# A change to a kernel

A Trainium2 kernel in raw Bass. Each change is traced through the code before it is run; then its result is given, and at the end why.

## The inputs

From the reference program:

~~~python
D_MODEL = 2048
BATCH = 1
SEQ = 256
DEPTH = 1
GLA_HEADS = 4
GLA_DK = (D_MODEL // 2) // GLA_HEADS
GLA_DV = D_MODEL // GLA_HEADS
GLA_GATE_RANK = 16
GLA_GATE_NORMALIZER = 16.0
GLA_CHUNK = 64
MLA_HEADS = 16
MLA_Q_RANK = D_MODEL // 4
MLA_KV_RANK = 512
MLA_NOPE = 128
MLA_ROPE = 64
MLA_V = 128
ROPE_THETA = 10000.0
Q_BLOCK = 128
FFN_HIDDEN = ((8 * D_MODEL // 3 + 255) // 256) * 256
NORM_EPS = 1e-6
N_MOD = 6
IN_WIDTHS = (GLA_HEADS * GLA_DK, GLA_HEADS * GLA_DK, GLA_HEADS * GLA_DV, GLA_HEADS * GLA_DV,
             GLA_GATE_RANK, MLA_Q_RANK, MLA_KV_RANK, MLA_ROPE, D_MODEL, D_MODEL)
IN_TOTAL = sum(IN_WIDTHS)
DEPTH_2 = 2
MEM_LEN = 256
HEAD_DIM = 128
MIX_W = D_MODEL
MEM_HEADS = 4
MEM_W = MEM_HEADS * HEAD_DIM
POOL_W = MIX_W - MEM_W
POOL_WINDOWS = (2, 4, 8, 16)
POOL_GROUPS = len(POOL_WINDOWS)
POOL_GC = POOL_W // POOL_GROUPS
NSA_W = MIX_W - MEM_W
NSA_HEADS = NSA_W // HEAD_DIM
NSA_KV_HEADS = 4
NSA_GROUP = NSA_HEADS // NSA_KV_HEADS
CMP_LEN = 32
def setup_inputs(seed=0):
    out = dict(first_inputs(seed))
    for name, value in second_inputs(seed + 1).items():
        if name != "x":
            out[name + "_2"] = value
    return out
def setup_inputs(seed=0):
    import zlib
    import numpy as np
    out = dict(_drawn_inputs(seed))
    spreads = {}
    factors = {'norm_mix_g': 8.0,
     'gla_onorm_g': 8.0,
     'mla_q_norm_g': 8.0,
     'mla_kv_norm_g': 8.0,
     'norm_ffn_g': 8.0,
     'mem_norm_g_2': 8.0,
     'a_pool_scale_2': 2.737,
     'kv_norm_g_2': 8.0,
     'cmp_pe_2': 4.339}
    for name, (base, spread) in spreads.items():
        noise = np.random.default_rng([zlib.crc32(name.encode()), seed]).standard_normal(out[name].shape)
        drawn = base * np.exp(spread * noise) if base else spread * noise
        out[name] = __import__('jax').numpy.asarray(drawn.astype(out[name].dtype))
    for name, factor in factors.items():
        out[name] = (out[name] * factor).astype(out[name].dtype)
    return out
~~~

## The kernel

This version passes the check below. Parts that the changes do not touch are left out, as marked.

~~~python
import math
from contextlib import ExitStack
import numpy as np
import concourse.bass as bass
from concourse import mybir
F32 = mybir.dt.float32
F32R = mybir.dt.float32r
I32 = mybir.dt.int32
ALU = mybir.AluOpType
ACT = mybir.ActivationFunctionType
AX = mybir.AxisListType
P = 128
S = 256
TT = S // P
D = 2048
DC = D // P
NT = 512
BLK = NT // P
# ... lines 19 to 21 left out
MLA_H, NOPE, ROPE, QR, KVR = 16, 128, 64, 512, 512
HALF_H = MLA_H // 2
FFN = 5632
FFN_PARTS = (6, 5)
MEM_H, HD = 4, 128
POOL_W, POOL_G, POOL_GC = 1536, 4, 384
NSA_H, NSA_G = 12, 4
CMP_LEN, CMP_STRIDE, CMP_HID = 32, 16, 256
NCMP = (S - CMP_LEN) // CMP_STRIDE + 1
# ... lines 31 to 50 left out
GLA_SLOTS = LEVELS + 1
# ... lines 52 to 65 left out
        at, w = CONST[name]
# ... lines 67 to 99 left out
    def __init__(self, name, tiles, kp, kc=4, width=NT, split=True, mode="T", dmas=1, rider=False):
        self.name, self.tiles, self.kp, self.kc, self.width = name, tiles, kp, kc, width
        self.split, self.mode, self.dmas, self.rider = split, mode, dmas, rider
# ... lines 103 to 106 left out
        self.body, self.turns = (b, tiles // b) if tiles % b == 0 and (b * kp) % 4 == 0 and mode != "A" else (tiles, 1)
# ... lines 108 to 135 left out
G = {}
# ... lines 137 to 155 left out
    _g.p1, _g.t1 = _p, _t
# ... lines 157 to 159 left out
    G[_g.name] = _g
# ... lines 161 to 195 left out
class Steps:
    def __init__(self, eng, sem):
        self.eng, self.sem, self.n = eng, sem, 0
    def wait(self, ins):
        self.n += 1
        ins.then_inc(self.sem, 1)
        self.eng.wait_ge(self.sem, self.n)
def program(nc, A, out):
    with ExitStack() as ctx:
# ... lines 205 to 208 left out
        KB = 1024
        RAW, WHI, WLO, XB, HB, OB, BIG, SMALL = (k * KB for k in (0, 32, 48, 64, 80, 112, 144, 192))
        def at(name, off, shape, dt=F32):
            return nc.alloc_sbuf_tensor_at(name, shape, dt, offset=base + off)
# ... lines 213 to 218 left out
        o_hi = at("o_hi", OB, [P, DC, S], F32R)
        o_lo = at("o_lo", OB + 16 * KB, [P, DC, S], F32R)
# ... lines 221 to 243 left out
        gate_b = at("gate_b", BIG, [P, DC, S])
        cq = at("cq", OB, [P, BLK, S])
        ckv = at("ckv", OB + 4 * KB, [P, BLK, S])
        cq_hi = at("cq_hi", BIG + 32 * KB, [P, BLK, S], F32R)
        cq_lo = at("cq_lo", BIG + 36 * KB, [P, BLK, S], F32R)
        ckv_hi = at("ckv_hi", BIG + 40 * KB, [P, BLK, S], F32R)
        ckv_lo = at("ckv_lo", BIG + 44 * KB, [P, BLK, S], F32R)
        mla_q = at("mla_q", HB, [P, HALF_H, S])
# ... lines 252 to 257 stand in the diff
        o_tmp = at("o_tmp", OB, [P, 2, BLK * S])
        h_tmp = at("h_tmp", HB, [P, BLK * S])
        sw_hi = at("sw_hi", BIG, [P, 24, S], F32R)
        sw_lo = at("sw_lo", BIG + 24 * KB, [P, 24, S], F32R)
        u_t = at("u_t", BIG, [P, 12, S])
        pool_hi = at("pool_hi", BIG + 12 * KB, [P, 12, S], F32R)
        pool_lo = at("pool_lo", BIG + 24 * KB, [P, 12, S], F32R)
        silu_z = at("silu_z", BIG + 36 * KB, [P, 12, S])
        run_a = at("run_a", OB, [P, 12, S])
        run_b = at("run_b", OB + 12 * KB, [P, 12, S])
        mem_q = at("mem_q", BIG, [P, MEM_H, S])
        mem_z = at("mem_z", BIG + 4 * KB, [P, MEM_H, S])
        pool_tmp = at("pool_tmp", BIG + 8 * KB, [P, 3 * S])
        mem_k = at("mem_k", HB + 8 * KB, [P, MEM_H, S])
        mem_v = at("mem_v", HB + 12 * KB, [P, TT, NT])
        kc = at("kc", BIG, [P, NSA_G, S])
# ... lines 274 to 278 left out
        nsa_q = at("nsa_q", BIG + 24 * KB, [P, NSA_H, S])
        z_pe = at("z_pe", OB, [P, CMP_LEN, NSA_G * NCMP])
        hidden = at("hidden", OB + 8 * KB, [P, 2, NSA_G * NCMP])
        k_cmp = at("k_cmp", OB + 16 * KB + 13 * KB, [P, NSA_G * NCMP])
        v_cmp = at("v_cmp", OB + 16 * KB + 14 * KB, [NCMP, NSA_G * HD])
        out_rows = at("out_rows", BIG, [P, TT, D])
        small = [SMALL]
        def keep(name, shape, dt=F32):
            off = small[0]
            small[0] += (4 * int(np.prod(shape[1:])) + 31) // 32 * 32
            assert base + small[0] <= nc.sbuf_usable_end, small[0]
            return at(name, off, shape, dt)
        const = keep("const", [P, CONST_W])
        cols = keep("cols", [P, VEC_W])
        mod = keep("mod", [P, 6 * DC])
        gain_eff = keep("gain_eff", [P, 2, DC])
        c_act = keep("c_act", [P, DC])
        rope_cos = keep("rope_cos", [P, S])
# ... lines 297 to 307 stand in the diff
        tile_ps = [ctx.enter_context(nc.psum_tensor(f"tile_ps{i}", [P, 1024], F32)) for i in range(2)]
        misc_ps = [ctx.enter_context(nc.psum_tensor(f"misc_ps{i}", [P, 1024], F32)) for i in range(2)]
        bank = [misc_ps[i // 2][:, (i % 2) * 512:(i % 2 + 1) * 512] for i in range(4)]
        def cst(name):
            a, w = CONST[name]
            return const[:, a:a + w]
        def vec(name, i=0, n=1):
# ... lines 315 to 321 stand in the diff
        SCRATCH, SOURCE, DEST, GAIN = {}, {}, {}, {}
        SHIFT = {"mix": mod[:, 0:DC], "ffn": mod[:, 3 * DC:4 * DC]}
        for name_, scr, src_, dst_, gain_ in (
                ("mem0", b_scr, mem_t[:], H_OUT, vec("mem_norm_g_2", 0, DC)),
                ("mem1", b_scr, mem_t[:], H_OUT, vec("mem_norm_g_2", DC, DC)),
# ... lines 327 to 342 left out
        piece_done = sem("piece_done")
# ... lines 344 to 351 left out
        ld_pos, ld_gla, ld_gk = sem("ld_pos"), sem("ld_gla"), sem("ld_gk")
# ... lines 353 to 358 left out
        tab_arg, tab_ready = sem("tab_arg"), sem("tab_ready")
# ... lines 360 to 363 left out
        at_s, at_masked, at_max, at_exp = sem("at_s"), sem("at_masked"), sem("at_max"), sem("at_exp")
        at_p, at_t, at_pt, at_o, at_fin = (sem(f"at_{n}") for n in ("p", "t", "pt", "o", "fin"))
# ... lines 366 to 381 left out
        def ffn_cols(part):
            first = sum(FFN_PARTS[:part]) * NT
            return lambda i, tb, g, q: ffn_in[:, 4 * q:4 * q + 4,
                                              bass.ds(i * (g.body // 2 * NT) + first + tb // 2 * NT + tb % 2 * FFN, NT)]
        def ffn_rows(part):
            c0 = sum(FFN_PARTS[:part]) * BLK
            def src(i, tb, g, q):
# ... lines 389 to 393 left out
        SRC = {"mem_k0": plain(mem_kv[0], 0), "mem_v0": plain(mem_kv[0], NT),
# ... lines 395 to 413 left out
        for hf in range(2):
# ... lines 415 to 437 left out
        def tile_is_done(eng, g, i, tb):
            eng.wait_ge(piece_done, g.p0 + (tb + 1) * g.kp + per(i, g.body * g.kp))
        def last_taken(eng, g, i, tb):
            t = g.t0 + tb - 1
            eng.wait_ge(taken[t % 2], t // 2 + 1 + per(i, g.body // 2))
        def ring(g, tb, q):
            return g.r0 + tb * g.slots + q * (g.slots // g.kp)
        def ring_ada(g, tb, q):
# ... lines 446 to 487 stand in the diff
        U0, FIN0 = {}, {}
        n_u = n_f = 0
        for name, us in UNITS.items():
            U0[name], FIN0[name] = n_u, n_f
            n_u += len(us)
            n_f += sum(u["last"] for u in us)
            UNITS[name] = us
        block = ctx.enter_context(nc.Block())
        @block.sync
        def _(sp):
            x_in, mem_in = A["x"][0], A["mem_2"][0]
            sp.dma_start(const[:], A["const"]).then_inc(ld_const, 16)
            n_vec = 0
            for name, (at0, w) in VECTORS.items():
                v = A[name]
# ... lines 503 to 530 left out
            def load(name):
                g = G[name]
                for i, _ in turns(sp, g):
                    for tb in range(g.body):
                        for q in range(g.kp):
# ... lines 536 to 540 left out
                            src = SRC[name](i, tb, g, q)
# ... lines 542 to 554 left out
            def mem_kv_load(i, name, after):
                sp.wait_ge(piece_done, G[after].p1)
                if i == 0:
                    sp.wait_ge(st_mkv, 64)
                sp.dma_start(mem_k[:].rearrange("p h n -> p (h n)"), mem_store[i][:, 0]).then_inc(ld_mkv, 16)
                sp.dma_start(mem_v[:].rearrange("p t n -> p (t n)"), mem_store[i][:, 1]).then_inc(ld_mkv, 16)
# ... lines 561 to 567 left out
            sp.dma_start(gla_const[:].rearrange("p a b c -> p (a b c)"), A["gla_const"]).then_inc(ld_gla, 16)
            sp.dma_start(gk_w[:], A["gla_gk_w"][0]).then_inc(ld_gk, 16)
            sp.dma_start(gk_b[:], A["gla_gk_b"]).then_inc(ld_gk, 16)
# ... lines 571 to 580 left out
            for name in ("pool_out", "nsa_kc", "nsa_vc", "nsa_ks", "nsa_vs", "nsa_kw", "nsa_vw",
                         "cmp_k1", "cmp_k2", "cmp_v1", "cmp_v2", "nsa_q", "nsa_gl", "nsa_zq", "nsa_qm", "nsa_zm"):
# ... lines 583 to 585 left out
            for tt in range(TT):
# ... lines 587 to 590 left out
            sp.wait_ge(st_mkv, 64)
        @block.gpsimd
        def _(pool):
            for i, name in enumerate(("positions", "positions_2")):
                if i:
                    all_taken(pool, G["mem_v1"])
# ... lines 597 to 604 stand in the diff
                return nc.tensor.matmul(o, l, r, start=start, stop=stop, skip_group_check=True)
            def product(name, x_hi, x_lo=None, ready=()):
                g = G[name]
                for s_, v_ in ready:
                    pe.wait_ge(s_, v_)
                for i, _ in turns(pe, g):
                    for tb in range(g.body):
# ... lines 612 to 615 left out
                        for q in range(g.kp):
# ... lines 617 to 627 left out
                            for c in range(g.kc):
                                k = q * g.kc + c
                                begin, end = k == 0, k == g.kp * g.kc - 1
                                for a, (wi, xx) in enumerate(passes):
                                    first, final = begin and a == 0, end and a == len(passes) - 1
# ... lines 633 to 649 left out
                            last.then_inc(piece_done, 1)
# ... lines 651 to 661 left out
            def norm(name):
                n = N[name]
                for j in range(n.n // 2):
# ... lines 665 to 667 left out
                    for e in range(2):
                        last = mm(bank[0][:, 0:S], ones, SCRATCH[name][0][:, j % 2, e * S:(e + 1) * S],
                                  j == 0 and e == 0, j == n.n // 2 - 1 and e == 1)
                    last.then_inc(nm_acc, 1)
            def rotate(name, rot, chunks):
                for j, t in enumerate(chunks):
                    k = ROPE0[name] + j
                    if k >= 2:
                        pe.wait_ge(rp_done, k - 1)
                    mm(bank[1 + k % 2][:, 0:t.shape[-1]], rot, t, True, True).then_inc(rp_rot, 1)
            def attention(name):
                us, u0, f0 = UNITS[name], U0[name], FIN0[name]
# ... lines 680 to 710 stand in the diff
            pe.wait_ge(ld_vec, 16 * N_VEC_DMA)
            for t in range(3):
                n = min(P, VEC_W - t * P)
                last = nc.tensor.transpose(bank[0][:, t * P:t * P + n], vec_rows[0:n, t, :], ident[0:n, 0:n])
            last.then_inc(vec_turned, 1)
            for k in range(8):
                if k % 4 == 0:
                    pe.wait_ge(ld_x if k else ld_mem, 16)
                src = x_rows if k >= 4 else mem_rows
                if k >= 2:
                    pe.wait_ge(turn_out[k % 2], k // 2)
                for c in range(4):
                    for tt in range(TT):
                        last = nc.tensor.transpose(tile_ps[k % 2][:, c * S + tt * P:c * S + (tt + 1) * P],
                                                   src[:, tt, (k % 4 * 4 + c) * P:(k % 4 * 4 + c + 1) * P], ident)
# ... lines 726 to 753 left out
            def decays(e):
                hd, tt, d = e // 4, e // 2 % 2, e % 2
# ... lines 756 to 765 left out
            def gla_scores(k):
                hd, tt = k // 2, k % 2
# ... lines 768 to 777 left out
                if tt:
                    if hd:
                        pe.wait_ge(gl_out, hd)
# ... lines 781 to 783 left out
            def gla_output(hd):
                pe.wait_ge(gl_red, 2 * hd + 2)
# ... lines 786 to 886 left out
        def _(act):
            own = Steps(act, act_step)
            f = nc.scalar.activation
            def cut(g, i, s_, p, r):
                act.wait_ge(landed[r % 4], LANDED[r] + per(i, 16 * g.body * g.slots // 4))
                if s_ >= 2:
                    act.wait_ge(piece_done, p - 1 + per(i, g.body * g.kp))
                f(w_hi[s_ % 2][:], w_raw[r % 4][:], ACT.Copy).then_inc(cut_hi, 1)
# ... lines 895 to 909 left out
            def copy_to(dst, func=ACT.Copy, scale=1.0, pre=()):
                def take(i, tb, g, ps, tk):
# ... lines 912 to 916 left out
                    src = ps[0:d.shape[0], 0:n]
                    if len(d.shape) == 3:
                        src = src.rearrange("p (a b) -> p a b", a=d.shape[1])
                    elif len(d.shape) == 4:
                        src = src.rearrange("p (a b c) -> p a b c", a=d.shape[1], b=d.shape[2])
                    f(d, src, func, scale=scale).then_inc(tk, 1)
# ... lines 923 to 927 left out
            def norm(name):
                n = N[name]
                sq = SCRATCH[name][0]
                src = SOURCE[name]
                for j in range(n.n // 2):
                    if j >= 2 or n.k:
                        act.wait_ge(nm_acc, n.a0 + j - 1 if j >= 2 else n.a0)
                    f(sq[:, j % 2, :].rearrange("p (a b) -> p a b", a=2), src(slice(2 * j, 2 * j + 2)),
                      ACT.Square).then_inc(nm_sq, 1)
                act.wait_ge(nm_var, n.k + 1)
                f(rstd[:], var[:], ACT.Sqrt).then_inc(nm_std, 1)
                if n.split:
                    tmp, hi = SCRATCH[name][1], DEST[name][0]
                    shift = SHIFT.get(name)
                    for c in range(n.n):
                        act.wait_ge(nm_t, n.c0 + c + 1)
                        f(hi[:, c, :], tmp[:, c % 2, :], ACT.Identity,
                          bias=shift[:, c:c + 1] if shift is not None else 0.0).then_inc(nm_hi, 1)
            def attention(name):
                us, u0 = UNITS[name], U0[name]
# ... lines 948 to 971 stand in the diff
                    dst = x if k >= 4 else mem_t
                    f(dst[:, k % 4 * 4:k % 4 * 4 + 4, :], tile_ps[0][:].rearrange("p (a b) -> p a b", a=4),
                      ACT.Copy).then_inc(turn_out[0], 1)
            act.wait_ge(vec_ready, 1)
            f(c_act[:], vec("c", 0, DC), ACT.Silu).then_inc(c_ready, 1)
# ... lines 977 to 980 left out
            for li in range(2):
                if li:
                    norm("mem1")
                product(f"mem_k{li}", copy_to(lambda i, tb, g, li=li: mem_k_out[:, li]))
                product(f"mem_v{li}", copy_to(lambda i, tb, g, li=li: mem_v_out[:, li]))
            norm("mix")
            stored = [(st_mkv, 64)]
            pair = lambda c0: (lambda i, tb, g: qk[:, bass.ds(per(i, 2 * g.body) + 2 * tb, 2), c0:c0 + 2, :])
# ... lines 989 to 992 left out
            for tt in range(TT):
                act.wait_ge(z_ready, tt + 1)
                la = log_a[:, tt, :]
                own.wait(f(la, misc_ps[tt][:], ACT.Abs))
                own.wait(f(la, la, ACT.Exp, scale=-1.0))
                f(la, la, ACT.Ln, bias=1.0).then_inc(z_abs, 1)
            for k in range(2 * GLA_H):
                for e in (2 * k, 2 * k + 1):
# ... lines 1001 to 1005 left out
                    f(decay[e % 2][:], misc_ps[e % 2][:].rearrange("p (a b) -> p a b", a=GLA_SLOTS),
                      ACT.Exp).then_inc(gl_ex, 1)
                if k % 2 == 0 and k:
                    hd = k // 2 - 1
                    act.wait_ge(gl_o, hd + 1)
                    f(qk[:, hd], tile_ps[1][:].rearrange("p (a b) -> p a b", a=4), ACT.Copy).then_inc(gl_out, 1)
            act.wait_ge(gl_o, GLA_H)
            f(qk[:, GLA_H - 1], tile_ps[1][:].rearrange("p (a b) -> p a b", a=4), ACT.Copy).then_inc(gl_out, 1)
            act.wait_ge(gl_out, GLA_H)
            for hd in range(GLA_H):
                norm(f"gla{hd}")
# ... lines 1017 to 1023 left out
            product("gla_wo")
            product("mla_cq", copy_to(lambda i, tb, g: cq[:, :, :], pre=[(piece_done, G["gla_wo"].p1)]))
            product("mla_ckv", copy_to(lambda i, tb, g: ckv[:, :, :]))
            product("mla_kr", copy_to(lambda i, tb, g: k_rope[:, :]))
            product("gate_b", copy_to(chunks(gate_b), ACT.Sigmoid, pre=[(taken[b], (G["gla_g"].t1 - b + 1) // 2) for b in range(2)]))
            all_taken(act, G["mla_ckv"])
# ... lines 1030 to 1036 stand in the diff
                product(f"mla_v{hf}", copy_to(lambda i, tb, g: mla_v[:, :, tb * NT:(tb + 1) * NT]))
                attention(f"mla{hf}")
            product("mla_wo")
            product("w_out")
            all_taken(act, G["w_out"])
            norm("ffn")
# ... lines 1043 to 1060 left out
            f(pool_hi[:], run_b[:], ACT.Copy).then_inc(pl_hi, 1)
# ... lines 1062 to 1084 left out
            def gate_take(i, tb, g, ps, tk):
                f(gates[:], ps[:].rearrange("p (a b) -> p a b", a=2)[:, :, 0:3 * NSA_H], ACT.Sigmoid).then_inc(tk, 1)
# ... lines 1087 to 1095 left out
            for k in (0, 2):
                act.wait_ge(turned, 8 + k + 1)
                f(out_rows[:, k // 2, 0:1024], tile_ps[0][:], ACT.Copy).then_inc(turn_out[0], 1)
        @block.vector
        def _(dve):
            v = nc.vector
            own = Steps(dve, dve_step)
# ... lines 1103 to 1124 left out
            def ada_piece(g, i, tb, q):
# ... lines 1126 to 1131 left out
                for c in range(4):
                    k = 4 * q + c
                    if k == 0:
                        ins = v.tensor_scalar(acc, w[:, c, :], c_act[:, 0:1], None, ALU.mult)
                    else:
# ... lines 1137 to 1140 left out
                        ins = v.scalar_tensor_tensor(acc, w[:, c, :], c_act[:, k:k + 1], acc, ALU.mult, ALU.add)
                    if c < 3:
                        ins.then_inc(ada_step, 1)
                    else:
                        ins.then_inc(ada_done, 1)
            def take_mod(a0, a1):
                dve.wait_ge(ada_sum, a1)
                m = slice(BLK * a0, BLK * a1)
                own.wait(v.tensor_tensor(mod[:, m], bank[3][:, m], vec("ada_b", 0, 6 * DC)[:, m], ALU.add))
            def gain(name, k, part):
                own.wait(v.scalar_tensor_tensor(gain_eff[:, k, :], mod[:, part * DC:(part + 1) * DC], 1.0,
                                                vec(name, 0, DC), ALU.add, ALU.mult))
            def step(i, tb, g, j, ins):
                ins.then_inc(tile_step, 1)
                k = STEPS[g.name]
                dve.wait_ge(tile_step, STEP0[g.name] + k * tb + j + 1 + per(i, k * g.body))
            def in_chunks(t, n=BLK):
                return t.rearrange("p (a b) -> p a b", a=n)
            def some(t, i, tb, g, n=BLK):
                return t[:, bass.ds(per(i, g.body * n) + tb * n, n), :]
            def split_to(i, tb, g, j, src, hi, lo, tk):
                step(i, tb, g, j, v.tensor_copy(hi, src))
                v.tensor_tensor(lo, src, f32(hi), ALU.subtract).then_inc(tk, 1)
            def norm(name):
                n = N[name]
                src, gain = SOURCE[name], GAIN[name]
# ... lines 1167 to 1169 left out
                v.tensor_scalar(var[:], bank[0][:, 0:S], 1.0 / (n.n * P), EPS, ALU.mult, ALU.add).then_inc(nm_var, 1)
                dve.wait_ge(nm_std, n.k + 1)
                own.wait(v.reciprocal(rstd[:], rstd[:]))
                if not n.split:
                    for c in range(n.n):
                        v.scalar_tensor_tensor(DEST[name][0][:, c, :], src(c), gain[:, c:c + 1], rstd[:],
                                               ALU.mult, ALU.mult).then_inc(nm_plain, 1)
# ... lines 1177 to 1179 left out
                for c in range(n.n + 1):
                    if c < n.n:
                        if n.c0 + c:
                            dve.wait_ge(nm_lo, n.c0 + max(c - 1, 0))
                        v.scalar_tensor_tensor(tmp[:, c % 2, :], src(c), gain[:, c:c + 1], rstd[:],
                                               ALU.mult, ALU.mult).then_inc(nm_t, 1)
                    if c:
                        e = c - 1
                        dve.wait_ge(nm_hi, n.c0 + e + 1)
                        if shift is None:
                            ins = v.tensor_tensor(lo[:, e, :], tmp[:, e % 2, :], f32(hi[:, e, :]), ALU.subtract)
                        else:
                            ins = v.scalar_tensor_tensor(lo[:, e, :], tmp[:, e % 2, :], shift[:, e:e + 1],
                                                         f32(hi[:, e, :]), ALU.add, ALU.subtract)
                        ins.then_inc(nm_lo, 1)
            def rotate(name, chunks, cos=None, sin=None):
                for j, t in enumerate(chunks):
                    k = ROPE0[name] + j
                    n = t.shape[-1] if len(t.shape) == 2 else t.shape[1] * t.shape[2]
                    dve.wait_ge(rp_rot, k + 1)
                    if k:
                        dve.wait_ge(rp_done, k)
                    src = bank[1 + k % 2][:, 0:n]
                    tmp = var[:, 0:n]
                    if len(t.shape) == 3:
                        src, tmp = (a.rearrange("p (a b) -> p a b", a=t.shape[1]) for a in (src, tmp))
                    v.tensor_tensor(tmp, src, sin if sin is not None else rope_sin[:], ALU.mult)
# ... lines 1207 to 1259 stand in the diff
                own.wait(v.tensor_scalar(t, a, 1.0 / (2 * math.pi), big, ALU.mult, ALU.add))
                own.wait(v.tensor_scalar(t, t, -big, None, ALU.add))
                hi = 6.28125
                mid = float(np.float32(round((2 * math.pi - hi) * 2 ** 20) / 2 ** 20))
                for c in (hi, mid, 2 * math.pi - hi - mid):
                    own.wait(v.scalar_tensor_tensor(a, t, -c, a, ALU.mult, ALU.add))
                pi = 3.1415925
                own.wait(v.tensor_scalar(a, a, pi, -pi, ALU.min, ALU.max))
                v.scalar_tensor_tensor(t, a, -1.0, a, ALU.mult, ALU.max).then_inc(tab_arg, 1)
                dve.wait_ge(tab_ready, 2 * k + 2)
            v.memset(half_pi, math.pi / 2).then_inc(dve_step, 1)
            own.n += 1
            dve.wait_ge(dve_step, 1)
            dve.wait_ge(vec_turned, 1)
            v.tensor_copy(cols[:], bank[0][:, 0:VEC_W]).then_inc(vec_ready, 1)
            for k in range(8):
                if k % 2:
                    dve.wait_ge(turned, k + 1)
                    dst = x if k >= 4 else mem_t
                    v.tensor_copy(dst[:, k % 4 * 4:k % 4 * 4 + 4, :], in_chunks(tile_ps[1][:])).then_inc(turn_out[1], 1)
# ... lines 1280 to 1291 left out
            for li in range(2):
                if li:
                    dve.wait_ge(piece_done, G["mem_v0"].p1)
# ... lines 1295 to 1309 left out
            for k in range(2 * GLA_H):
                hd, tt = k // 2, k % 2
                if k:
                    dve.wait_ge(gl_att, k)
                for d in range(2):
# ... lines 1315 to 1321 left out
                    v.tensor_tensor(k_lev[:, d, 0:LEVELS, :], kk.broadcast_to([P, LEVELS, P]), ex[:, 0:LEVELS, :],
                                    ALU.mult).then_inc(gl_qk, 1)
                dve.wait_ge(gl_att, k + 1)
                if tt == 0 and hd:
                    dve.wait_ge(gl_o, hd)
                sc = tile_ps[0][:].rearrange("p (l i) -> p l i", l=GLA_SLOTS)
                own.wait(v.tensor_tensor(sc, sc, gla_const[:, 2], ALU.mult))
                if tt:
                    v.tensor_copy(gla_att[:, 1, :], tile_ps[1][:, 0:P])
                v.tensor_reduce(gla_att[:, 2 * tt, :], tile_ps[0][:].rearrange("p (l i) -> p i l", l=GLA_SLOTS),
                                AX.X, ALU.add).then_inc(gl_red, 1)
# ... lines 1333 to 1375 left out
            def residual(tmp, part=None):
                def take(i, tb, g, ps, tk):
# ... lines 1378 to 1382 left out
                    gate = mod[:, bass.ds(per(i, g.body * BLK) + part * DC + tb * BLK, BLK)].unsqueeze(2)
# ... lines 1384 to 1391 left out
            def up(i, tb, g, ps, tk):
# ... lines 1393 to 1404 left out
                at_ = bass.ds(per(i, n * BLK) + tb // 2 * BLK, BLK)
                hi, lo = sw_hi[:, at_, :], sw_lo[:, at_, :]
# ... lines 1407 to 1418 left out
            src, bufs = u_t, (run_a, run_b)
            for j in range(POOL_G):
# ... lines 1421 to 1423 left out
                src = d
            for g_ in range(POOL_G):
# ... lines 1426 to 1430 left out
                ins = v.scalar_tensor_tensor(run_b[:, cs, :], s_[:, cs, :], 0.5 ** (g_ + 1), u_t[:, cs, :],
# ... lines 1432 to 1441 left out
            def pool_take(i, tb, g, ps, tk):
# ... lines 1443 to 1446 left out
                scale = cols[:, a:a + 3].unsqueeze(2).broadcast_to([P, 3, S])
# ... lines 1448 to 1461 left out
            for n_, (kv, t) in enumerate((("k", kc), ("v", vc))):
                if n_:
                    dve.wait_ge(piece_done, G["cmp_k1"].p1)
                for a in range(2):
                    z = t[:].rearrange("p g (n b) -> p b g n", b=CMP_STRIDE)[:, :, :, a:a + NCMP]
                    for gg in range(NSA_G):
                        pe_ = vec("cmp_pe_2", n_ * CMP_LEN + 16 * a, 16).unsqueeze(2).broadcast_to([P, 16, NCMP])
                        ins = v.tensor_tensor(z_pe[:, 16 * a:16 * a + 16, gg * NCMP:(gg + 1) * NCMP], z[:, :, gg, :],
# ... lines 1470 to 1511 left out
    A = {name[3:]: nc.dram_tensor(name, a.shape, mybir.dt.from_np(a.dtype), kind="ExternalInput").ap()
         for name, a in arrays.items()}
# ... lines 1514 to 1517 left out
~~~

## The check

Each version is built for the chip and then run in the instruction-level simulator with its race detector on. The run must end, and the outputs must be finite and agree with the reference within bounds. A version can fail by a data race, a semaphore race, a deadlock, NaN or inf, wrong values, a read of memory that it has not written, or a refusal by the build. The simulator fills memory that was never written with NaN and refuses most reads of bytes that still belong to an earlier tile.

## Change 1, to the kernel above

~~~diff
--- before.py
+++ after.py
@@ -252,6 +252,7 @@
         mla_k = at("mla_k", HB + 8 * KB, [P, HALF_H, S])
         mla_qr = at("mla_qr", HB + 16 * KB, [P, BLK, S])
         mla_v = at("mla_v", HB + 20 * KB, [P, TT, HALF_H * P])
+        probs = at("probs", HB + 28 * KB, [P, 2, 2 * S])
         mla_tmp = at("mla_tmp", BIG + 32 * KB, [P, BLK * S])
         nscratch_o = at("nscratch_o", OB + 8 * KB, [P, 2, 2 * S])
         ntmp_o = at("ntmp_o", OB + 12 * KB, [P, 2, S])
@@ -297,11 +298,10 @@
         rope_sin = keep("rope_sin", [P, S])
         rstd = keep("rstd", [P, S])
         var = keep("var", [P, S])
-        probs = keep("probs", [P, 3, S])
-        probs_t = keep("probs_t", [P, 2, TT, P])
-        stats = keep("stats", [P, 16])
-        ada_acc = [probs[:, 0:2, :].rearrange("p a b -> p (a b)"),
-                   probs_t[:].rearrange("p a b c -> p (a b c)")]
+        probs_t = keep("probs_t", [P, 2, 2 * TT * P])
+        angles = at("angles", small[0] - 4 * KB, [P, 3, S])
+        stats = keep("stats", [P, 20])
+        ada_acc = [probs_t[:, i, :] for i in range(2)]
         gates = keep("gates", [P, TT, 3 * NSA_H])
         k_rope = keep("k_rope", [P, S])
         assert small[0] <= (nc.sbuf_usable_end - base), small
@@ -315,7 +315,7 @@
             a, _ = VECTORS[name]
             return cols[:, a + i:a + i + n]
         ident, ones = cst("ident"), cst("ones")
-        half_pi = stats[:, 15:16]
+        half_pi = stats[:, 16:17]
         h_hi32, h_lo32 = h_hi[:].bitcast(F32), h_lo[:].bitcast(F32)
         b_scr, o_scr = (nscratch_b, ntmp_b), (nscratch_o, ntmp_o)
         H_OUT = (h_hi, h_lo)
@@ -446,42 +446,48 @@
             return ring(g, tb, q) + (g.mode != "A")
         def psum_tile(g, tb):
             return tile_ps[(g.t0 + tb) % 2], taken[(g.t0 + tb) % 2]
+        def pair_unit(h, tt, nk, scores, v, **rest):
+            unit = dict(nk=nk, scale=HD ** -0.5, add=None, mul=None, gate=None, z=None, first=True, last=True,
+                        q=slice(tt * P, tt * P + P), scores=[scores(h + e) for e in range(2)],
+                        v=[v(h + e) for e in range(2)])
+            unit.update(rest)
+            return unit
         def mla_units(hf):
-            units = []
-            for h in range(HALF_H):
-                r = slice(64 * (h % 2), 64 * (h % 2) + 64)
-                for tt in range(TT):
-                    q = slice(tt * P, tt * P + P)
-                    nk = (tt + 1) * P
-                    units.append(dict(
-                        scores=[(mla_q[:, h, q], mla_k[:, h, 0:nk]), (mla_qr[r, h // 2, q], k_rope[r, 0:nk])],
-                        nk=nk, scale=(NOPE + ROPE) ** -0.5, add=cst("causal")[:, 2 * P - nk:2 * P], gate=None,
-                        mul=None, v=[mla_v[:, j, h * P:(h + 1) * P] for j in range(tt + 1)], first=True, last=True,
-                        chunk=hf * HALF_H + h, q=q, z=None))
-            return units
+            def unit(h, tt):
+                q, nk = slice(tt * P, tt * P + P), (tt + 1) * P
+                def scores(h):
+                    r = slice(64 * (h % 2), 64 * (h % 2) + 64)
+                    return [(mla_q[:, h, q], mla_k[:, h, 0:nk]), (mla_qr[r, h // 2, q], k_rope[r, 0:nk])]
+                return pair_unit(h, tt, nk, scores, lambda h: [mla_v[:, j, h * P:(h + 1) * P] for j in range(tt + 1)],
+                                 scale=(NOPE + ROPE) ** -0.5, add=cst("causal")[:, 2 * P - nk:2 * P],
+                                 chunk=hf * HALF_H + h)
+            return [unit(h, tt) for h in range(0, HALF_H, 2) for tt in range(TT)]
         def mem_units():
-            return [dict(scores=[(mem_q[:, h, tt * P:tt * P + P], mem_k[:, h, :])], nk=S, scale=HD ** -0.5, add=None,
-                         gate=None, mul=None, v=[mem_v[:, j, h * P:(h + 1) * P] for j in range(TT)], first=True,
-                         last=True, chunk=12 + h, q=slice(tt * P, tt * P + P), z=mem_z[:, h, tt * P:tt * P + P])
-                    for h in range(MEM_H) for tt in range(TT)]
+            def unit(h, tt):
+                q = slice(tt * P, tt * P + P)
+                return pair_unit(h, tt, S, lambda h: [(mem_q[:, h, q], mem_k[:, h, :])],
+                                 lambda h: [mem_v[:, j, h * P:(h + 1) * P] for j in range(TT)],
+                                 chunk=12 + h, z=mem_z[:, h:h + 2, q])
+            return [unit(h, tt) for h in range(0, MEM_H, 2) for tt in range(TT)]
         def nsa_units():
             units = []
-            for h in range(NSA_H):
-                g = h // (NSA_H // NSA_G)
-                gv = slice(g * HD, (g + 1) * HD)
+            group = lambda h: h // (NSA_H // NSA_G)
+            gv = lambda h: slice(group(h) * HD, (group(h) + 1) * HD)
+            for h in range(0, NSA_H, 2):
                 for tt in range(TT):
-                    q = slice(tt * P, tt * P + P)
-                    nk = (tt + 1) * P
-                    common = dict(scale=HD ** -0.5, chunk=h, q=q, z=silu_z[:, h, q])
-                    units.append(dict(common, scores=[(nsa_q[:, h, q], k_cmp[:, g * NCMP:(g + 1) * NCMP])], nk=NCMP,
-                                      add=cst("cmp_add")[:, tt * NCMP:(tt + 1) * NCMP],
-                                      mul=cst("cmp_mul")[:, tt * NCMP:(tt + 1) * NCMP],
-                                      gate=gates[:, tt, 3 * h:3 * h + 1], v=[v_cmp[:, gv]], first=True, last=False))
+                    q, nk = slice(tt * P, tt * P + P), (tt + 1) * P
+                    gate = lambda b: gates[:, tt, 3 * h + b:3 * h + b + 4:3]
+                    rest = dict(chunk=h, z=silu_z[:, h:h + 2, q])
+                    at_ = slice(tt * NCMP, (tt + 1) * NCMP)
+                    units.append(pair_unit(
+                        h, tt, NCMP, lambda h: [(nsa_q[:, h, q], k_cmp[:, group(h) * NCMP:(group(h) + 1) * NCMP])],
+                        lambda h: [v_cmp[:, gv(h)]], add=cst("cmp_add")[:, at_], mul=cst("cmp_mul")[:, at_],
+                        gate=gate(0), last=False, **rest))
                     for b, (k, v) in enumerate(((ks, vs), (kw, vw))):
-                        units.append(dict(common, scores=[(nsa_q[:, h, q], k[:, g, 0:nk])], nk=nk,
-                                          add=cst("causal")[:, 2 * P - nk:2 * P], mul=None,
-                                          gate=gates[:, tt, 3 * h + 1 + b:3 * h + 2 + b],
-                                          v=[v[:, j, gv] for j in range(tt + 1)], first=False, last=b == 1))
+                        units.append(pair_unit(
+                            h, tt, nk, lambda h: [(nsa_q[:, h, q], k[:, group(h), 0:nk])],
+                            lambda h: [v[:, j, gv(h)] for j in range(tt + 1)],
+                            add=cst("causal")[:, 2 * P - nk:2 * P], gate=gate(1 + b), first=False, last=b == 1, **rest))
             return units
         UNITS = {"mla0": mla_units(0), "mla1": mla_units(1), "mem_a": mem_units(), "nsa": nsa_units(),
                  "mem_b": mem_units()}
@@ -597,8 +603,8 @@
                     for j in range(2):
                         pool.dma_start(mem_store[j][:, 0], mem_k_out[:, j].rearrange("p h n -> p (h n)")).then_inc(st_mkv, 16)
                         pool.dma_start(mem_store[j][:, 1], mem_v_out[:, j].rearrange("p t n -> p (t n)")).then_inc(st_mkv, 16)
-                    pool.wait_ge(at_t, U0["mem_a"] + len(UNITS["mem_a"]))
-                pool.dma_start(probs[:, 2, :].bitcast(I32), A[name].broadcast_to([P, S])).then_inc(ld_pos, 16)
+                    pool.wait_ge(at_o, U0["mem_a"] + len(UNITS["mem_a"]))
+                pool.dma_start(angles[:, 2, :].bitcast(I32), A[name].broadcast_to([P, S])).then_inc(ld_pos, 16)
         @block.tensor
         def _(pe):
             def mm(o, l, r, start, stop):
@@ -680,31 +686,39 @@
                 n, fins = len(us), f0
                 for s_ in range(n + 3):
                     if s_ < n:
-                        u = us[s_]
+                        u, nk = us[s_], us[s_]["nk"]
                         if u0 + s_ >= 2:
                             pe.wait_ge(at_masked, u0 + s_ - 1)
-                        for e, (l, r) in enumerate(u["scores"]):
-                            last = mm(bank[s_ % 2][:, 0:u["nk"]], l, r, e == 0, e == len(u["scores"]) - 1)
+                        for hd, pairs in enumerate(u["scores"]):
+                            for e, (l, r) in enumerate(pairs):
+                                last = mm(bank[s_ % 2][:, hd * nk:(hd + 1) * nk], l, r, hd == 0 and e == 0,
+                                          e == len(pairs) - 1)
                         last.then_inc(at_s, 1)
                     if 0 <= s_ - 2 < n:
                         e, u = s_ - 2, us[s_ - 2]
                         pe.wait_ge(at_p, u0 + e + 1)
                         if u0 + e:
                             pe.wait_ge(at_pt, u0 + e)
-                        for j in range(len(u["v"])):
-                            k = min(P, u["nk"] - j * P)
-                            last = nc.tensor.transpose(bank[2][0:k, j * P:(j + 1) * P],
-                                                       probs[:, (u0 + e) % 3, j * P:j * P + k], ident)
+                        nk, nv = u["nk"], len(u["v"][0])
+                        for hd in range(2):
+                            for j in range(nv):
+                                k = min(P, nk - j * P)
+                                a = hd * nv + j
+                                last = nc.tensor.transpose(bank[2][0:k, a * P:(a + 1) * P],
+                                                           probs[:, (u0 + e) % 2, hd * nk + j * P:hd * nk + j * P + k], ident)
                         last.then_inc(at_t, 1)
                     if 0 <= s_ - 3 < n:
                         e, u = s_ - 3, us[s_ - 3]
                         pe.wait_ge(at_pt, u0 + e + 1)
                         if u["first"] and fins:
                             pe.wait_ge(at_fin, fins)
-                        for j, v in enumerate(u["v"]):
-                            k = min(P, u["nk"] - j * P)
-                            last = mm(bank[3][:, 0:P], v, probs_t[0:k, (u0 + e) % 2, j, :],
-                                      u["first"] and j == 0, u["last"] and j == len(u["v"]) - 1)
+                        nv = len(u["v"][0])
+                        for hd, vs_ in enumerate(u["v"]):
+                            for j, v in enumerate(vs_):
+                                k = min(P, u["nk"] - j * P)
+                                a = hd * nv + j
+                                last = mm(bank[3][:, hd * P:(hd + 1) * P], v, probs_t[0:k, (u0 + e) % 2, a * P:(a + 1) * P],
+                                          u["first"] and a == 0, u["last"] and j == nv - 1)
                         fins += u["last"]
                         last.then_inc(at_o, 1)
             pe.wait_ge(ld_const, 16)
@@ -948,24 +962,25 @@
                 n = len(us)
                 for s_ in range(n + 2):
                     if s_ < n:
-                        k = u0 + s_
-                        p = probs[:, k % 3, 0:us[s_]["nk"]]
+                        k, nk = u0 + s_, us[s_]["nk"]
                         act.wait_ge(at_max, k + 1)
-                        f(p, p, ACT.Exp, bias=stats[:, k % 4:k % 4 + 1],
-                          accum_out=stats[:, 4 + k % 4:5 + k % 4]).then_inc(at_exp, 1)
+                        for hd in range(2):
+                            p = probs[:, k % 2, hd * nk:(hd + 1) * nk]
+                            c = 2 * (k % 2) + hd
+                            last = f(p, p, ACT.Exp, bias=stats[:, c:c + 1], accum_out=stats[:, 4 + c:5 + c])
+                        last.then_inc(at_exp, 1)
                     if 0 <= s_ - 2 < n:
                         k, u = u0 + s_ - 2, us[s_ - 2]
                         act.wait_ge(at_t, k + 1)
                         if k >= 2:
                             act.wait_ge(at_o, k - 1)
-                        nv = len(u["v"])
+                        w = 2 * len(u["v"][0]) * P
                         r = min(P, u["nk"])
-                        f(probs_t[0:r, k % 2, 0:nv, :], bank[2][0:r, 0:nv * P].rearrange("p (a b) -> p a b", a=nv),
-                          ACT.Copy).then_inc(at_pt, 1)
+                        f(probs_t[0:r, k % 2, 0:w], bank[2][0:r, 0:w], ACT.Copy).then_inc(at_pt, 1)
             def tables(k):
                 act.wait_ge(tab_arg, k + 1)
-                f(rope_sin[:], probs[:, 1, :], ACT.Sin).then_inc(tab_ready, 1)
-                f(rope_cos[:], probs[:, 0, :], ACT.Sin, scale=-1.0, bias=half_pi).then_inc(tab_ready, 1)
+                f(rope_sin[:], angles[:, 1, :], ACT.Sin).then_inc(tab_ready, 1)
+                f(rope_cos[:], angles[:, 0, :], ACT.Sin, scale=-1.0, bias=half_pi).then_inc(tab_ready, 1)
             for k in range(8):
                 if k % 2 == 0:
                     act.wait_ge(turned, k + 1)
@@ -1030,7 +1045,7 @@
             norm("cq")
             norm("ckv")
             for hf in range(2):
-                free = [(piece_done, G["gate_b"].p1)] if hf == 0 else [(at_o, U0["mla0"] + 2 * HALF_H)]
+                free = [(piece_done, G["gate_b"].p1)] if hf == 0 else [(at_o, U0["mla0"] + len(UNITS["mla0"]))]
                 product(f"mla_qn{hf}", copy_to(lambda i, tb, g: mla_q[:, 4 * tb:4 * tb + 4, :], pre=free))
                 product(f"mla_qr{hf}", copy_to(lambda i, tb, g: mla_qr[:, :, :]))
                 product(f"mla_k{hf}", copy_to(lambda i, tb, g: mla_k[:, 4 * tb:4 * tb + 4, :]))
@@ -1207,53 +1222,61 @@
                     own.wait(v.tensor_tensor(t, t, cos if cos is not None else rope_cos[:], ALU.mult))
                     v.tensor_tensor(t, t, tmp, ALU.add).then_inc(rp_done, 1)
                 dve.wait_ge(rp_done, k + 1)
+            def both(t):
+                return t.unsqueeze(1).broadcast_to([P, 2, t.shape[-1]])
             def attention(name):
                 us, u0, fins = UNITS[name], U0[name], FIN0[name]
                 n = len(us)
                 for s_ in range(n + 4):
-                    if s_ < n:
-                        u, k = us[s_], u0 + s_
-                        p = probs[:, k % 3, 0:u["nk"]]
-                        dve.wait_ge(at_s, k + 1)
-                        if k >= 3:
-                            dve.wait_ge(at_t, k - 2)
-                        if u["add"] is None:
-                            v.tensor_scalar(p, bank[s_ % 2][:, 0:u["nk"]], u["scale"], None, ALU.mult).then_inc(at_masked, 1)
-                        else:
-                            v.scalar_tensor_tensor(p, bank[s_ % 2][:, 0:u["nk"]], u["scale"], u["add"],
-                                                   ALU.mult, ALU.add).then_inc(at_masked, 1)
-                        dve.wait_ge(at_masked, k + 1)
-                        v.tensor_reduce(stats[:, k % 4:k % 4 + 1], p, AX.X, ALU.max, negate=True).then_inc(at_max, 1)
-                    if 0 <= s_ - 1 < n:
-                        u, k = us[s_ - 1], u0 + s_ - 1
-                        p = probs[:, k % 3, 0:u["nk"]]
-                        r = stats[:, 8 + k % 2:9 + k % 2]
-                        dve.wait_ge(at_exp, k + 1)
-                        own.wait(v.reciprocal(r, stats[:, 4 + k % 4:5 + k % 4]))
-                        if u["mul"] is not None:
-                            rg = stats[:, 10 + k % 2:11 + k % 2]
-                            own.wait(v.tensor_tensor(rg, r, u["gate"], ALU.mult))
-                            v.scalar_tensor_tensor(p, p, rg, u["mul"], ALU.mult, ALU.mult).then_inc(at_p, 1)
-                        elif u["gate"] is not None:
-                            v.tensor_scalar(p, p, r, u["gate"], ALU.mult, ALU.mult).then_inc(at_p, 1)
-                        else:
-                            v.tensor_scalar(p, p, r, None, ALU.mult).then_inc(at_p, 1)
                     if 0 <= s_ - 4 < n and us[s_ - 4]["last"]:
                         u, k = us[s_ - 4], u0 + s_ - 4
                         dve.wait_ge(at_o, k + 1)
-                        hi, lo = o_hi[:, u["chunk"], u["q"]], o_lo[:, u["chunk"], u["q"]]
-                        src = bank[3][:, 0:P]
+                        pair = slice(u["chunk"], u["chunk"] + 2)
+                        hi, lo = o_hi[:, pair, u["q"]], o_lo[:, pair, u["q"]]
+                        src = in_chunks(bank[3][:, 0:2 * P], 2)
                         if fins:
                             dve.wait_ge(at_fin, fins)
                         fins += 1
                         if u["z"] is not None:
-                            own.wait(v.tensor_tensor(var[:, 0:P], src, u["z"], ALU.mult))
-                            src = var[:, 0:P]
+                            own.wait(v.tensor_tensor(in_chunks(var[:], 2), src, u["z"], ALU.mult))
+                            src = in_chunks(var[:], 2)
                         own.wait(v.tensor_copy(hi, src))
                         v.tensor_tensor(lo, src, f32(hi), ALU.subtract).then_inc(at_fin, 1)
+                    if s_ < n:
+                        u, k = us[s_], u0 + s_
+                        w = 2 * u["nk"]
+                        p, sc = in_chunks(probs[:, k % 2, 0:w], 2), in_chunks(bank[s_ % 2][:, 0:w], 2)
+                        dve.wait_ge(at_s, k + 1)
+                        if k >= 2:
+                            dve.wait_ge(at_t, k - 1)
+                        if u["add"] is None:
+                            ins = v.tensor_scalar(p, sc, u["scale"], None, ALU.mult)
+                        else:
+                            ins = v.scalar_tensor_tensor(p, sc, u["scale"], both(u["add"]), ALU.mult, ALU.add)
+                        ins.then_inc(at_masked, 1)
+                        dve.wait_ge(at_masked, k + 1)
+                        c = 2 * (k % 2)
+                        v.tensor_reduce(stats[:, c:c + 2], p, AX.X, ALU.max, negate=True).then_inc(at_max, 1)
+                    if 0 <= s_ - 1 < n:
+                        u, k = us[s_ - 1], u0 + s_ - 1
+                        c = 2 * (k % 2)
+                        p = in_chunks(probs[:, k % 2, 0:2 * u["nk"]], 2)
+                        r = stats[:, 8 + c:10 + c]
+                        dve.wait_ge(at_exp, k + 1)
+                        own.wait(v.reciprocal(r, stats[:, 4 + c:6 + c]))
+                        if u["gate"] is not None:
+                            rg = stats[:, 12 + c:14 + c]
+                            own.wait(v.tensor_tensor(rg, r, u["gate"], ALU.mult))
+                            r = rg
+                        rr = r.unsqueeze(2).broadcast_to([P, 2, u["nk"]])
+                        ins = v.tensor_tensor(p, p, rr, ALU.mult)
+                        if u["mul"] is not None:
+                            own.wait(ins)
+                            ins = v.tensor_tensor(p, p, both(u["mul"]), ALU.mult)
+                        ins.then_inc(at_p, 1)
             def tables(k):
                 dve.wait_ge(ld_pos, 16 * (k + 1))
-                pos, a, t = probs[:, 2, :], probs[:, 1, :], probs[:, 0, :]
+                pos, a, t = angles[:, 2, :], angles[:, 1, :], angles[:, 0, :]
                 own.wait(v.tensor_copy(a, pos.bitcast(I32)))
                 own.wait(v.tensor_scalar(a, a, cst(("freq_mla", "freq_nsa")[k]), None, ALU.mult))
                 big = 1.5 * 2.0 ** 23
~~~

### Trace

1. Hunks in order.
- Layout: `probs` moves to `HB + 28 * KB` as [P,2,512]. `probs_t` becomes [P,2,512], `angles` lies over its first 3 KiB, `stats` has 20 columns, and `ada_acc` is the two `probs_t` slots. `half_pi` goes to column 16.
- Units: each now holds two heads (mla, mem, nsa).
- GpSimd: the second positions load waits on `at_o` and writes `angles`.
- PE: two heads share banks 0/1 (scores), 2 (transposes) and 3 (output).
- ACT: two Exps per unit and a wider copy; the tables read `angles`; the `free` count becomes `len(UNITS["mla0"])`.
- DVE: paired operations, the finishing step first, and `angles` in `tables`.

2. Space. The old keeps were 3072 + 2048 + 64 = 5184 bytes; the new ones are 4096 + 96 = 4192, so the tail shrinks. `probs_t` takes exactly 4096 bytes, so `small[0] - 4 * KB` is its start and `angles` covers bytes 0 to 3071. `probs` covers HB+28 to HB+32 KiB. `mla_v` starts at HB+20 and holds 2*1024*4 = 8 KiB, so it ends at HB+28. `mem_v` ends at HB+16. No printed attention operand overlaps it.

3. Unit counts. mla: 4 pairs * 2 = 8 per half; mem: 2*2 = 4; nsa: 6*2*3 = 36. `U0` is 0, 8, 16, 20, 56, all even, so `s_ % 2` and `k % 2` agree. The `free` count is 0+8 `at_o` increments, which matches. The old `2 * HALF_H` would have asked for 16; that line was changed. The lambdas over `k`, `v`, `tt` and `q` are called inside `pair_unit` at once, so late binding does no harm. Gate slice: h=10, b=2 gives 32:36:3, elements 32 and 35 of 36.

4. Does the second head's score lose or inherit data? At nk=256 the columns are 0:256 and 256:512, exactly one 2 KiB bank. Only `hd == 0 and e == 0` starts. The Trainium skill's PSUM page says the first flagged matmul clears the whole bank's bits over its quadrants, and later unflagged matmuls overwrite where the bit is clear. Head 1's first matmul therefore overwrites and its rope matmul adds. A second start would leave head 0's data alone, but none is issued. The row halves 0:64 and 64:128 are separated by a full 128-row matmul of head 1.

5. Output bank 3: `u["first"] and a == 0` starts once. Head 1 at a=nv lands on clear bits in columns 128:256. nsa units 1 and 2 start nothing and add to both halves. After the last unit, the next first unit waits `at_fin`. This is sound for all three families.

6. Bank 2: a runs to 3 for nk=256, columns to 512. The copy reads w = 2*nv*128 columns and r = min(128, nk) rows. For nk=15: rows 0:15, columns 0:256, all written by the two transposes. For nk=128: w=256. No unwritten bytes are read.

7. `probs` with two slots rather than three: `if k >= 2: dve.wait_ge(at_t, k - 1)`. At k=2 the wait is 1, so unit 0's transposes are done; at k=7 it is 6, unit 5's. Those transposes follow `at_p`, so Exp and scaling are done too.

8. Could that tighter wait deadlock with the finishing step moved to the front? In DVE trip s, the finish of unit s-4 needs its output matmul, issued in PE trip s-1. That needs `at_p` of s-3 (DVE trip s-2), `at_masked` of s-3, and `at_pt` of s-4. ACT trip s-2 gives the last, needing `at_max` of s-2. Everything precedes trip s. Next, `at_t` of unit s-2 comes in PE trip s, after scores s (need `at_masked` of s-2), `at_p` of s-2 (DVE trip s-1) and `at_pt` of s-3 (ACT trip s-1). PE's `at_fin` wait comes last in its trip, and DVE meets it at the head of trip s from `at_o` given in trip s-1. There is no cycle; the tails n+2, n+3, n+4 drain alike.

9. `stats`: maxima 0:4, sums 4:8, reciprocals 8:12, gated 12:16, `half_pi` 16, disjoint. Unit k's maxima overwrite unit k-2's after DVE waited `at_exp` for k-2. ACT overwrites sums only after `at_max` of k, behind the waited reciprocal of k-2. `r` and `rg` are rewritten after `at_t` of k-2, behind `at_p`. The two Exps signal through the second only; the Trainium skill calls ScalarE's queue strict FIFO, and both are ACTIVATEs on it.

10. Operands. `both(u["add"])` is [P,2,nk] with a zero step; only `sc` is in PSUM, so the one-PSUM-input rule for VectorE holds. The reduction gives [P,2]. The finish uses `o_hi[:, pair, u["q"]]` as [P,2,128] with z of the same shape and all 256 columns of `var`; each reuse of `var` waits `at_fin`. nsa chunks stop at 11, below `k_cmp` in `o_lo` chunk 13.

11. `angles` over `probs_t`. The second load writes `angles[:, 2]`, the first half of `probs_t` slot 1. `pool.wait_ge(at_o, ...)` is 16+4 = 20, the last read of `probs_t` by mem_a; the old `at_t` would have been too early. `tables(1)` waits `ld_pos` 32, and ACT reads both planes before its own nsa copies if its `tables(1)` call precedes them, as nsa's rotations need.

12. First load: it now lands in `ada_acc[1]`, where it used to land in a third plane no accumulator touched. If ada pieces ran before `tables(0)` this would race. The calls are in left-out lines. The `half_pi` memset stands early, and old `tables` already wrote `ada_acc[0]`, so some ordering had to exist; the printed lines show no fault.

13. `probs` in HB against the normalised input. For mla, DVE writes after `at_s`, and PE completes in order after `gate_b`. For mem_a, `mem_k` already lies in HB. For nsa, a later `nsa_qm` product would read damaged data if `h_lo` covers HB+28 then. `mem_q` and `mem_z` fit over the first 8 KiB of BIG, where `kc` lies, so they can be made before nsa attention. The order is in left-out lines.

14. Weighing. Every printed chain closes: banks, slots, waits and operands. The riskiest new access is the positions load into `probs_t`, closed on its second use by `pool.wait_ge(at_o, U0["mem_a"] + len(UNITS["mem_a"]))`; its first use and the HB lifetime during nsa rest on unseen call order. A pass is forecast; a data race from the first load would be the likeliest failure.

Verdict before the run: it passes the check (chance of passing: 77 in 100).

### Result

The version failed with a data race.

~~~text
PsumBankConflict: PSUM bank conflict (core 0): PE WRITE(misc_ps0) and the earlier PE WRITE(misc_ps0) both use PSUM bank 4, partitions 0-31, and nothing orders them: the earlier instruction is PE instruction #5986 and engine PE is only synchronized with PE instructions through #5984. PSUM collision: two Tensor Engine matmuls from different row tiles (stationary operands at SBUF partitions 0 and 64, tiling mode 64x128) write the same PSUM bank quadrant (partitions 0-127 and 0-127) without ordering. The PE array runs different row tiles of one tiling mode concurrently; on trn2 this is NRT error 1004 (PSUM_COLLISION) at 4 or more fp32 columns per matmul and silently wrong sums at 1-2 columns.
Prior Instruction I-6651 :  PE Matmult out=[dt.float32@misc_ps0_set:[[1024, 128], [1, 128]]] in=[dt.float32@k_rope_141_set:[[256, 64], [1, 128]], dt.float32@mla_qr_95_set:[[1024, 64], [1, 128]]] start_tensor_calc=False stop_tensor_calc=True tile_size=(64, 128) tile_position=(0, 0) 
Current Instruction I-6653 :  PE Matmult out=[dt.float32@misc_ps0_set+128:[[1024, 128], [1, 128]]] in=[dt.float32@k_rope_141_set+16384:[[256, 64], [1, 128]], dt.float32@mla_qr_95_set+65536:[[1024, 64], [1, 128]]] start_tensor_calc=False stop_tensor_calc=True tile_size=(64, 128) tile_position=(64, 0)  update:S[at_s]++1
~~~

## Trying a fix

The message names two PE matmuls in `misc_ps0`, the bank of unit 0's scores. I-6651 writes columns 0:128 and is head 0's second product, with `mla_qr` and `k_rope` on rows 0:64. I-6653 writes from column 128 and is head 1's, on rows 64:128. The prior one is #5986; PE is synchronized only through #5984. The change put both heads in `bank[s_ % 2]`, so `r = slice(64 * (h % 2), ...)` now brings two row tiles into one bank; before, each head had its own unit and `at_masked` separated reuses. The check does not count head 1's full-height matmul between them as ordering them. A repair must make PE wait for head 0's rope matmul before head 1's. A semaphore does this without another bank. No other printed attention matmul mixes row tiles in one bank.

~~~diff
--- before.py
+++ after.py
@@ -363,4 +363,5 @@
         gl_red, gl_o, gl_out = sem("gl_red"), sem("gl_o"), sem("gl_out")
         at_s, at_masked, at_max, at_exp = sem("at_s"), sem("at_masked"), sem("at_max"), sem("at_exp")
+        at_row = sem("at_row")
         at_p, at_t, at_pt, at_o, at_fin = (sem(f"at_{n}") for n in ("p", "t", "pt", "o", "fin"))
         pl_t, pl_hi, pl_lo = sem("pl_t"), sem("pl_hi"), sem("pl_lo")
@@ -692,6 +693,10 @@
                         for hd, pairs in enumerate(u["scores"]):
                             for e, (l, r) in enumerate(pairs):
+                                if hd and e:
+                                    pe.wait_ge(at_row, u0 + s_ + 1)
                                 last = mm(bank[s_ % 2][:, hd * nk:(hd + 1) * nk], l, r, hd == 0 and e == 0,
                                           e == len(pairs) - 1)
+                                if e and not hd:
+                                    last.then_inc(at_row, 1)
                         last.then_inc(at_s, 1)
                     if 0 <= s_ - 2 < n:
~~~

Head 0's rope matmul raises `at_row` when it completes, and head 1's waits for it, so the row tiles no longer overlap. Only mla units have a second pair; they hold indices 0 to 15, so `u0 + s_ + 1` counts exactly, and each later increment follows the wait. The awaited matmul is already issued, so no deadlock arises. The new semaphore is a small risk; the larger one is a hidden fault in nsa, where `probs` lies in HB and call order is unseen. Chance of passing: 80 in 100.

The patched version passed the check.

The pass confirms the cause in simulation; the patched version was not run on a chip. The patch cures the fault: `at_row` orders head 1's rope matmul after head 0's completes and gives up only their overlap and that of PE work queued behind the wait. "A repair must make PE wait" is too strong: a separate bank, or pairing heads of equal parity, would also keep two row tiles out of one bank.

## Why change 1 failed

The deciding rule is on the skill's PSUM page: different row tiles may not access one PSUM bank at the same time, and software must synchronise them. Disjoint columns do not help. Before the change each unit held one head, and adjacent units alternated `bank[s_ % 2]`; a return to a bank waited on `at_masked`. The check reports that nothing orders the two writes; the run does not show that they would overlap on a chip with a full-array matmul between them.

The trace in hindsight. Step 4 met the very pair and dismissed it: "The row halves 0:64 and 64:128 are separated by a full 128-row matmul of head 1." It assumed that an intervening matmul in PE program order counts as synchronisation between row tiles. The changed score loop showed no `pe.wait_ge` inside `for hd, pairs`, and the slices alone were enough to raise the question.

Step 14's "Every printed chain closes: banks, slots, waits and operands" is therefore false for the score banks. It ranked the first positions load as the likeliest data race, and step 12 left that load unresolved; the message does not name it. Those lines stand unaltered in the patched version, and its pass shows no fault there in simulation. The same holds for step 13's worry over HB.

Step 7's transposes-first argument and step 8's trip count agree with the code. Step 4's point about one `start` per bank is right but concerns the written bits, not bank access.

To carry over. When a change puts matmuls with fewer than 128 contraction rows into one PSUM bank, list each operand's start partition: for the check, writes from different row tiles of one tiling mode to one 32-partition quadrant of that bank must be ordered by a wait or an explicit drain, whatever the columns and whatever matmul stands between.
